# A change to a kernel

A Trainium2 kernel in Tile. Each change is traced through the code before it is run; then its result is given, and at the end why.

## The inputs

From the reference program:

~~~python
D_MODEL = 1024
BATCH = 1
SEQ = 256
DEPTH = 2
MIX_WIDTH = D_MODEL
MLA_HEADS = 8
MLA_V = (MIX_WIDTH // 2) // MLA_HEADS
MLA_NOPE = 64
MLA_ROPE = 32
MLA_Q_LORA = D_MODEL // 4
MLA_KV_LORA = D_MODEL // 8
FOX_HEADS = 8
FOX_HEAD_DIM = (MIX_WIDTH // 2) // FOX_HEADS
FOX_W = FOX_HEADS * FOX_HEAD_DIM
IN_SPLITS = (MLA_Q_LORA, MLA_KV_LORA, MLA_ROPE, FOX_W, FOX_W, FOX_W, FOX_HEADS)
IN_COLS = sum(IN_SPLITS)
Q_BLOCK = 128
ROPE_THETA = 10000.0
D_FF = D_MODEL * 7 // 2
N_EXPERTS = 8
TOP_K = 2
EPS = 1e-6
DEPTH_2 = 1
HEAD_DIM = 64
RWKV_HEADS = 8
RWKV_DIM = RWKV_HEADS * HEAD_DIM
LORA_W = 64
LORA_A = 64
LORA_G = 128
RWKV_COLS = 3 * RWKV_DIM + LORA_W + LORA_A + LORA_G
ATTN_PATTERNS = ((128, 1), (512, 4), (2048, 16))
ATTN_HEADS_PER_GROUP = 4
ATTN_HEADS = ATTN_HEADS_PER_GROUP * len(ATTN_PATTERNS)
ATTN_DIM = ATTN_HEADS * HEAD_DIM
ATTN_COLS = 3 * ATTN_DIM
ATTN_OUT_DIM = ATTN_HEADS_PER_GROUP * HEAD_DIM
ROT_DIM = HEAD_DIM // 4
ROPE_THETA_2 = 500000.0
def setup_inputs(seed=0):
    out = dict(first_inputs(seed))
    for name, value in second_inputs(seed + 1).items():
        if name != "x":
            out[name + "_2"] = value
    return out
def setup_inputs(seed=0):
    import zlib
    import numpy as np
    out = dict(_drawn_inputs(seed))
    spreads = {}
    factors = {'q_norm_g': 3.171,
     'norm1_g_2': 2.999,
     'a_gate0_2': 2.722,
     'gn_w_2': 25.458,
     'gn_b_2': 22.396,
     'q_norm_g_2': 6.99,
     'k_norm_g_2': 8.0,
     'b_merge_2': 6.474,
     'b_router_group_2': 33.715,
     'b_router_expert_2': 38.968,
     'norm2_g_2': 7.449}
    for name, (base, spread) in spreads.items():
        noise = np.random.default_rng([zlib.crc32(name.encode()), seed]).standard_normal(out[name].shape)
        drawn = base * np.exp(spread * noise) if base else spread * noise
        out[name] = jnp.asarray(drawn.astype(out[name].dtype))
    for name, factor in factors.items():
        out[name] = (out[name] * factor).astype(out[name].dtype)
    return out
~~~

## The kernel

This version passes the check below. Parts that the changes do not touch are left out, as marked.

~~~python
import math
from contextlib import ExitStack
import numpy as np
import concourse.bass as bass
import concourse.tile as tile
from concourse import mybir
FT = mybir.dt.float32
FR = mybir.dt.float32r
I32 = mybir.dt.int32
AF = mybir.ActivationFunctionType
OP = mybir.AluOpType
AX = mybir.AxisListType
# ... lines 13 to 130 left out
class Ring:
# ... lines 132 to 139 left out
    def pump(self, limit=None):
        while self.issued < len(self.queue) and self.issued != limit:
            src = [s for s in self.sources if s[2] < s[1] and (s[3] is None or self.issued < s[3])]
            if not src:
                break
            src = src[0]
            src[2] += 1
            view, parts = self.queue[self.issued]
            t = src[0].tile([P, src[4]], FT, tag="w", name=f"w{self.issued}")
            for dst, ap in parts:
                self.eng.dma_start(out=dst(t), in_=ap)
            self.live.append(view(t))
            self.held.append(src)
            self.issued += 1
    def get(self):
        self.pump()
        return self.live.pop(0)
    def free(self, n=1):
        for _ in range(n):
            self.held.pop(0)[2] -= 1
        self.pump()
class Kern:
    def __init__(self, tc, I, out, ctx):
        self.tc, self.nc, self.I, self.out, self.ctx = tc, tc.nc, I, out, ctx
        nc = self.nc
        self.const = ctx.enter_context(tc.tile_pool(name="const", bufs=1))
        self.ringp = ctx.enter_context(tc.tile_pool(name="ring", bufs=NRING))
        self.ring = Ring(nc, nc.sync)
        self.ring.add(self.ringp, NRING, width=4160)
    def c(self, name):
        for cat, t in ((CAT, "C"), (CAT1, "C1"), (CAT2, "C2"), (CAT3, "C3")):
            if name in cat:
                o, w = cat[name]
                return getattr(self, t)[:, o:o + w]
        raise KeyError(name)
    def colblocks(self, w, n0, n1, step=512):
        for a in range(n0, n1, step):
            b = min(a + step, n1)
            self.ring.plan(
                lambda t, k=w.shape[0] // P, n=b - a: t[:, :k * n].rearrange("p (c n) -> p c n", c=k),
                [(lambda t, k=w.shape[0] // P, n=b - a: t[:, :k * n].rearrange("p (c n) -> p c n", c=k),
                  w[:, a:b].rearrange("(c p) n -> p c n", p=P))])
    def rowblocks(self, w, k0, k1):
        n = w.shape[1]
        g = 4096 // n
        for a in range(k0, k1, g):
            b = min(a + g, k1)
            f = lambda t, k=b - a: t[:, :k * n].rearrange("p (c n) -> p c n", c=k)
            self.ring.plan(f, [(f, w[a * P:b * P, :].rearrange("(c p) n -> p c n", p=P))])
    def vector_rows(self, pool, eng, names, tag="vr"):
        rows = pool.tile([P, P], FT, name="vr", tag=tag, bufs=1)
        r, at = 0, []
        for name in names:
            a = self.I[name]
            k = int(np.prod(a.shape)) // P
            eng.dma_start(out=rows[r:r + k, :], in_=bass.AP(tensor=a.tensor, offset=a.offset, ap=[[P, k], [1, P]]))
            at.append((name, r, k, a.shape[0] if len(a.shape) > 1 else 1))
            r += k
        return rows, r, at
    def vector_cols(self, psum, rows, r, at, tag="vps"):
        cols = self.b1c.tile([P, r], FT, name="vc_" + at[0][0])
        ps = psum.tile([P, 512], FT, name="vps", tag=tag, bufs=1)
        self.nc.tensor.transpose(ps[:, :r], rows[:r, :], self.ident[:r, :r])
        self.nc.vector.tensor_copy(cols, ps[:, :r])
        for name, o, k, lead in at:
            k //= lead
            self.vec[name] = [cols[:, o + j * k:o + (j + 1) * k] for j in range(lead)]
    def setup_routers(self):
        nc, I = self.nc, self.I
        self.rw1 = self.b1c.tile([P, NC, 32], FT, name="rw1")
        nc.vector.memset(self.rw1, 0.0)
        nc.sync.dma_start(out=self.rw1[:, :, 0:8], in_=I["router_w"][0].rearrange("(c p) e -> p c e", p=P))
        self.rw2 = self.c2.tile([P, NC, 64], FT, name="rw2")
        nc.vector.memset(self.rw2, 0.0)
        nc.sync.dma_start(out=self.rw2[:, :, 0:4], in_=I["w_router_group_2"][0].rearrange("(c p) e -> p c e", p=P))
        nc.sync.dma_start(out=self.rw2[:, :, 4:36], in_=I["w_router_expert_2"][0].rearrange("(c p) e -> p c e", p=P))
        self.rb2 = self.c2.tile([P, 36], FT, name="rb2")
        for n, o, k in (("b_router_group_2", 0, 4), ("b_router_expert_2", 4, 32)):
            nc.sync.dma_start(out=self.rb2[:, o:o + k], in_=bass.AP(tensor=I[n].tensor, offset=I[n].offset,
                                                                      ap=[[0, P], [1, k]]))
    def start(self):
        nc, tc, I = self.nc, self.tc, self.I
        self.C = self.const.tile([P, CONST.shape[1]], FT, name="C")
        self.ident = self.c("ident")
        self.epst = self.const.tile([P, 1], FT, name="epst")
        nc.vector.memset(self.epst, EPS)
        self.dummy = self.const.tile([P, 1], FT, name="dummy")
        self.rst = self.const.tile([P, 2, T], FT, name="rst")
        self.vec = {}
        with tc.tile_pool(name="xld", bufs=2) as xp, tc.tile_pool(name="xps", bufs=2, space=PSUM) as pp:
            xs = [xp.tile([P, D], FT, name="x", tag="x") for t in range(NT)]
            nc.sync.dma_start(out=self.C, in_=I["_const"])
            first = self.vector_rows(xp, nc.sync, ["c", "attn_norm_g", "ada_b"])
            self.ring.pump(0)
            for t in range(NT):
# ... lines 235 to 241 stand in the diff
            scratch = xp.tile([P, 3, T], FT, tag="rs", name="rs", bufs=2)
            self.load_positions(nc.sync, I["positions"], scratch)
            self.rope2 = self.c2.tile([P, 2, T], FT, tag="rope2", name="rope2")
            scratch2 = xp.tile([P, 3, T], FT, tag="rs", name="rs", bufs=2)
            self.load_positions(nc.sync, I["positions_2"], scratch2)
            self.fb = self.b1d.tile([P, 2, 8], FT, name="fb")
            nc.sync.dma_start(out=self.fb, in_=bass.AP(
                tensor=I["fox_forget_b"].tensor, offset=I["fox_forget_b"].offset, ap=[[0, P], [1, 16]]))
            self.ring.pump()
            self.vector_cols(pp, *first)
            self.ada_prep()
            for t in range(NT):
                for c0 in range(0, NC, 4):
                    ps = pp.tile([P, 4, P], FT, name="xps", tag="xps")
                    for c in range(4):
                        nc.tensor.transpose(ps[:, c], xs[t][:, (c0 + c) * P:(c0 + c + 1) * P], self.ident)
                    nc.vector.tensor_copy(self.xT[:, c0:c0 + 4, t * P:(t + 1) * P], ps)
            self.vector_cols(pp, *second)
            self.rope_table(scratch, self.c("invf1"), self.c("sgn1"), self.rope1)
            self.rope_table(scratch2, self.c("invf2"), self.c("sgn2"), self.rope2)
    def stat(self, pool, ps, src, first, last, scale=1.0, tag="sq", bufs=2):
        sq = pool.tile([P, T], FT, tag=tag, name="sq", bufs=bufs)[:, :src.shape[-1]]
        self.nc.scalar.activation(sq, src, AF.Square, scale=scale)
        self.nc.tensor.matmul(ps, self.c("ones"), sq, start=first, stop=last)
    def stat_end(self, r, ps, n, eps):
        self.nc.scalar.activation(r, ps, AF.Sqrt, bias=eps, scale=1.0 / n)
        self.nc.vector.reciprocal(r, r)
    def rstd(self, pool, psum, chunks, n, eps, name, tag="n"):
        k = len(chunks)
        ps = psum.tile([P, 512], FT, tag=tag, name="rps", **({"bufs": 1} if tag == "n" else {}))[:, :T]
        for j, ch in enumerate(chunks):
            self.stat(pool, ps, ch, j == 0, j == k - 1)
        r = pool.tile([P, T], FT, tag="rstd", name=name, bufs=2)
        self.stat_end(r, ps, n, eps)
        return r
    def preload(self, func, after=None):
        if after is None:
            self.nc.scalar.activation(self.dummy, self.epst, func)
        else:
            self.nc.scalar.activation(self.dummy, after[:, 0:1], func, bias=self.epst, scale=0.0)
    def rms_mod(self, pool, g1, shift, r):
        nc = self.nc
        h = pool.tile([P, NC, T], FT, tag="h", name="h")
        for c in range(NC):
            nc.vector.scalar_tensor_tensor(h[:, c], self.xT[:, c], g1[:, c:c + 1], r, op0=OP.mult, op1=OP.mult)
            if shift is not None:
                nc.scalar.activation(h[:, c], h[:, c], AF.Identity, bias=shift[:, c:c + 1])
        return h
    def rms_mod_parts(self, pool, tmp, g1, shift, r):
        nc = self.nc
        hi, lo = self.pair(pool, [P, NC, T], "hs")
        for c in range(NC):
            t = tmp.tile([P, T], FT, tag="ht", name="ht", bufs=2)
            nc.vector.scalar_tensor_tensor(t, self.xT[:, c], g1[:, c:c + 1], r, op0=OP.mult, op1=OP.mult)
            nc.scalar.activation(hi[:, c], t, AF.Identity, bias=shift[:, c:c + 1])
            nc.vector.scalar_tensor_tensor(lo[:, c], t, shift[:, c:c + 1], hi[:, c].bitcast(FT),
                                           op0=OP.add, op1=OP.subtract)
        return hi, lo
    def pair(self, pool, shape, tag, bufs=1):
        return [pool.tile(shape, FR, tag=tag + x, name=tag + x, bufs=bufs) for x in "hl"]
    def split(self, hi, lo, src):
        self.nc.scalar.activation(hi, src, AF.Copy)
        self.nc.vector.tensor_tensor(lo, src, hi.bitcast(FT), op=OP.subtract)
    def split_w(self, pool, W, n0, m, bufs=4):
        K = W.shape[1]
        parts = [t[:, :K * m].rearrange("p (k m) -> p k m", k=K) for t in self.pair(pool, [P, 1024], "ws", bufs)]
        self.split(*parts, W[:, :, n0:n0 + m])
        return parts
    def product(self, ps, a, b, start, stop):
        pe = self.nc.tensor
        pe.matmul(ps, a[0], b[0], start=start, stop=False)
        pe.matmul(ps, a[0], b[1], start=False, stop=False)
        pe.matmul(ps, a[1], b[0], start=False, stop=stop)
    def gemm3(self, ps, w, h):
        K = w[0].shape[1]
        for k in range(K):
            self.product(ps, [x[:, k] for x in w], [x[:, k] for x in h], k == 0, k == K - 1)
    def gemm_t(self, ps, W, n0, m, h, ks=None):
        K = W.shape[1]
        for k in range(K):
            self.nc.tensor.matmul(ps, W[:, k, n0:n0 + m], h[:, k], start=(k == 0), stop=(k == K - 1))
    def ada_prep(self):
        nc = self.nc
        self.cpad = self.b1d.tile([P, NC, 32], FT, name="cpad")
        nc.vector.memset(self.cpad, 0.0)
        nc.scalar.activation(self.cpad[:, :, 0], self.vec["c"][0], AF.Silu)
        self.mod = [self.b1c.tile([P, 48], FT, name=f"mod{l}") for l in range(2)]
        self.g1 = [self.b1c.tile([P, 2, NC], FT, name=f"g1_{l}") for l in range(2)]
    def ada_step(self, l, j, pool, psum, tag="g"):
        nc = self.nc
        W = self.ring.get()
        ps = psum.tile([P, 512], FT, tag=tag, name="aps")
        for k in range(NC):
            for g in range(4):
                nc.tensor.matmul(ps[32 * g:32 * g + 32, :P], self.cpad[:, k], W[:, k, g * P:(g + 1) * P],
                                 start=(k == 0), stop=(k == NC - 1))
        self.ring.free()
        row = pool.tile([P, P], FT, tag="arow", name="arow")
        nc.scalar.activation(row, ps[:, :P], AF.Copy)
        ps2 = psum.tile([P, 512], FT, tag=tag, name="aps2")
        nc.tensor.transpose(ps2[:, :P], row, self.ident)
        self.ada_end(l, j, ps2[:, 0:P:32])
    def ada_sums(self, l, j, W, acc, k0, k1):
        vec = self.nc.vector
        for k in range(k0, k1):
            c = self.cpad[:, k, 0:1]
            if k:
                vec.scalar_tensor_tensor(acc, W[:, k], c, acc, op0=OP.mult, op1=OP.add)
            else:
                vec.tensor_scalar(acc, W[:, k], c, None, op0=OP.mult)
    def ada_sums_end(self, l, j, acc, pool, psum):
        nc = self.nc
        ps = psum.tile([P, 2, P], FT, tag="a", name="aps", bufs=1)
        for g in range(4):
            nc.tensor.matmul(ps[32 * g:32 * g + 32, 0], self.c("ones")[:, :32], acc[:, g * P:(g + 1) * P],
                             start=True, stop=True)
        row = pool.tile([P, P], FT, tag="arow", name="arow")
        nc.scalar.activation(row, ps[:, 0], AF.Copy)
        nc.tensor.transpose(ps[:, 1], row, self.ident)
        self.ada_end(l, j, ps[:, 1, 0:P:32])
    def ada_end(self, l, j, ps):
        nc = self.nc
        nc.vector.tensor_add(self.mod[l][:, 4 * j:4 * j + 4], ps, self.vec["ada_b"][l][:, 4 * j:4 * j + 4])
        for which, (sc, name) in enumerate(((1, "attn_norm_g"), (4, "ffn_norm_g"))):
            if j == 2 * sc + 1:
                nc.vector.scalar_tensor_tensor(self.g1[l][:, which], self.mod[l][:, 8 * sc:8 * sc + 8], 1.0,
                                               self.vec[name][l], op0=OP.add, op1=OP.mult)
    def load_positions(self, eng, positions, s):
        eng.dma_start(out=s[:, 0].bitcast(I32), in_=bass.AP(
            tensor=positions.tensor, offset=positions.offset, ap=[[0, P], [1, T]]))
    def rope_table(self, s, invf, sgn, out):
        nc = self.nc
        pi, ang, k = s[:, 0].bitcast(I32), s[:, 1], s[:, 2]
        nc.vector.tensor_copy(k, pi)
        nc.vector.tensor_scalar(ang, k, invf, None, op0=OP.mult)
        nc.vector.tensor_scalar(k, ang, 1.0 / TWO_PI, None, op0=OP.mult)
        nc.vector.tensor_scalar(k, k, ROUND, None, op0=OP.add)
        nc.vector.tensor_scalar(k, k, -ROUND, None, op0=OP.add)
        nc.vector.scalar_tensor_tensor(ang, k, -PI_A, ang, op0=OP.mult, op1=OP.add)
        nc.vector.scalar_tensor_tensor(ang, k, -PI_B, ang, op0=OP.mult, op1=OP.add)
        nc.vector.tensor_scalar(ang, ang, 3.1415925, -3.1415925, op0=OP.min, op1=OP.max)
        nc.scalar.activation(out[:, 1], ang, AF.Sin)
        nc.scalar.activation(k, ang, AF.Sin, scale=0.5)
        nc.vector.tensor_mul(k, k, k)
        nc.vector.tensor_scalar(out[:, 0], k, -2.0, 1.0, op0=OP.mult, op1=OP.add)
        nc.vector.tensor_scalar(out[:, 1], out[:, 1], sgn, None, op0=OP.mult)
def _spread(n, what):
    m = len(what)
    return {i: what[i * m // n] for i in range(n) if i * m // n != (i + 1) * m // n}
class Block1(Kern):
    ADA0 = 2, 3, 0, 1
    def plan_mixer(self, l, fill):
        I = self.I
        w = I["w_in"][l]
        self.colblocks(w, 0, 416, 416)
        self.ring.plan(
            lambda t: (t[:, :1536].rearrange("p (c n) -> p c n", c=2), t[:, 1536:2560]),
            [(lambda t: t[:, :1536].rearrange("p (c n) -> p c n", c=2),
              I["w_uq"][l].rearrange("(c p) n -> p c n", p=P)),
# ... lines 401 to 411 stand in the diff
        dst = self.pair(pool, [P, 4, T], "on")
        for j in range(4):
            o = pool.tile([P, T], FT, tag="ht", name="on", bufs=2)
            nc.vector.scalar_tensor_tensor(o, src[:, j], g[:, j:j + 1], r, op0=OP.mult, op1=OP.mult)
            self.split(dst[0][:, j], dst[1][:, j], o)
        return dst
    def mixer(self, l, pool, keep, psum, fill):
        nc, ring = self.nc, self.ring
        act, vec, pool_e, pe = nc.scalar, nc.vector, nc.gpsimd, nc.tensor
        mod = self.mod[l]
        def mm(shape, name, tag="sc", bufs=2):
            return psum.tile(shape, FT, tag=tag, name=name, bufs=bufs)
        def g(shape, name):
            return psum.tile(shape, FT, tag="g", name=name)
        if l == 0:
            ps = psum.tile([P, 512], FT, tag="n", name="rps", bufs=1)[:, :T]
            for c in range(NC):
                self.stat(keep, ps, self.xT[:, c], c == 0, c == NC - 1)
            self.stat_end(self.rst[:, 0], ps, D, self.epst)
        hs = self.rms_mod_parts(pool, keep, self.g1[l][:, 0], mod[:, 0:8], self.rst[:, 0])
        WA = ring.get()
        krs = pool.tile([P, NC, 64], FT, tag="kw", name="krs")
        vec.tensor_copy(krs[:, :, 0:32], WA[:, :, 384:416])
        vec.tensor_copy(krs[:, :, 32:48], WA[:, :, 400:416])
        vec.tensor_copy(krs[:, :, 48:64], WA[:, :, 384:400])
        pa, pb = g([P, 2, T], "pa"), g([P, 2, T], "pb")
        for m in range(3):
            self.gemm3((pa[:, m] if m < 2 else pb[:, 0]), self.split_w(keep, WA, m * P, P, 2), hs)
        self.gemm3(pb[:64, 1], self.split_w(keep, krs, 0, 64, 2), hs)
        ring.free()
        c3 = pool.tile([P, 3, T], FT, tag="c3", name="c3")
        act.activation(c3[:, 0:2], pa, AF.Copy)
        act.activation(c3[:, 2], pb[:, 0], AF.Copy)
        cos, sin = self.rope1[:, 0], self.rope1[:, 1]
        kr = pool.tile([P, 2, T], FT, tag="rt", name="kr")[:32]
        vec.tensor_mul(kr[:, 0], pb[0:32, 1], cos[0:32])
        vec.tensor_mul(kr[:, 1], pb[32:64, 1], sin[32:64])
        vec.tensor_add(kr[:, 0], kr[:, 0], kr[:, 1])
        k96 = pool.tile([96, 8, T], FT, tag="k96", name="k96")
        pool_e.tensor_copy(k96[64:96], kr[:, 0, None, :].to_broadcast([32, 8, T]))
        WQ, WKV = ring.get()
        wq8 = WQ.rearrange("p c (h n) -> p c h n", h=8)
        wkv8 = WKV.rearrange("p (h n) -> p h n", h=8)
        qw = pool.tile([P, 2, 1024], FT, tag="qw", name="qw")
        kw = pool.tile([P, 512], FT, tag="kw", name="kw")
        v4 = lambda k, o, n: qw[:, k, o:o + 8 * n].rearrange("p (h n) -> p h n", h=8)
        for k in range(2):
            sw = v4(k, 256, 32)
            vec.tensor_copy(v4(k, 0, 32), wq8[:, k, :, 64:96])
            vec.tensor_copy(sw[:, :, 0:16], wq8[:, k, :, 80:96])
            vec.tensor_copy(sw[:, :, 16:32], wq8[:, k, :, 64:80])
            vec.tensor_copy(v4(k, 512, 64), wq8[:, k, :, 0:64])
        vec.tensor_copy(kw.rearrange("p (h n) -> p h n", h=8), wkv8[:, :, 0:64])
        rq = self.rstd(keep, psum, [c3[:, 0], c3[:, 1]], 256, self.epst, "rq")
        rk = self.rstd(keep, psum, [c3[:, 2]], 128, self.epst, "rk")
        for j in range(3):
            gn = self.vec["q_norm_g"][l][:, j:j + 1] if j < 2 else self.vec["kv_norm_g"][l]
            vec.scalar_tensor_tensor(c3[:, j], c3[:, j], gn, rq if j < 2 else rk, op0=OP.mult, op1=OP.mult)
        q96 = pool.tile([96, 8, T], FT, tag="q96", name="q96")
        for gr in range(2):
            rt = pool.tile([P, 2, T], FT, tag="rt", name="rt")
            px = mm([P, 2, T], "px")
            for i in range(2):
                for k in range(2):
                    o = 256 * i + P * gr
                    pe.matmul(px[:, i], qw[:, k, o:o + P], c3[:, k], start=(k == 0), stop=(k == 1))
            vec.tensor_mul(rt[:, 0], px[:, 0], cos)
            vec.tensor_mul(rt[:, 1], px[:, 1], sin)
            for j in range(4):
                b = slice(32 * j, 32 * j + 32)
                vec.tensor_add(q96[64:96, 4 * gr + j], rt[b, 0], rt[b, 1])
        for hp in range(4):
            pn = mm([P, 2, T], "pn")
            for k in range(2):
                pe.matmul(pn[:, 0], qw[:, k, 512 + P * hp:512 + P * hp + P], c3[:, k], start=(k == 0), stop=(k == 1))
            pe.matmul(pn[:, 1], kw[:, P * hp:P * hp + P], c3[:, 2], start=True, stop=True)
            for j in range(2):
                act.activation(q96[0:64, 2 * hp + j], pn[64 * j:64 * j + 64, 0], AF.Copy)
                vec.tensor_copy(k96[0:64, 2 * hp + j], pn[64 * j:64 * j + 64, 1])
        vm = pool.tile([P, NT, 512], FT, tag="vm", name="vm")
        for t in range(NT):
            pv = mm([P, 512], "pv")
            pe.matmul(pv, c3[:, 2, t * P:(t + 1) * P], wkv8[:, :, 64:128], start=True, stop=True)
            act.activation(vm[:, t], pv, AF.Copy)
        ring.free()
        fill(1)
        cm = self.c("causal")
        parts = ((0, P, 0, P), (P, 384, P, T))
        def attend(score, V, scale, name, between=lambda: None):
            oT = pool.tile([P, 4, T], FT, tag="oT", name="oT")
            for hp in range(4):
                s = pool.tile([P, 2, 384], FT, tag="s", name="s", bufs=3)
                mx = pool.tile([P, 4, 2, 2], FT, tag="mx", name="mx", bufs=4)
                for j in range(2):
                    ps = mm([P, 512], "sc")
                    for i, (o0, o1, q0, k1) in enumerate(parts):
                        score(ps, 2 * hp + j, o0, o1, q0, k1)
                        vec.tensor_tensor_reduce(s[:, j, o0:o1], ps[:, o0:o1], cm[:, T - k1:], 1.0, NEG,
                                                 op0=OP.add, op1=OP.max, accum_out=mx[:, 0, j, i:i + 1])
                vec.tensor_scalar(mx[:, 1], mx[:, 0], -scale, None, op0=OP.mult)
                for j in range(2):
                    for i, (o0, o1, q0, k1) in enumerate(parts):
                        act.activation(s[:, j, o0:o1], s[:, j, o0:o1], AF.Exp, bias=mx[:, 1, j, i:i + 1], scale=scale,
                                       accum_out=mx[:, 2, j, i:i + 1])
                vec.reciprocal(mx[:, 3], mx[:, 2])
                po = mm([P, 512], "po", "po", 1)
                for j in range(2):
                    hh, b = 2 * hp + j, 64 * j
                    for i, (o0, o1, q0, k1) in enumerate(parts):
                        vec.tensor_scalar(s[:, j, o0:o1], s[:, j, o0:o1], mx[:, 3, j, i:i + 1], None, op0=OP.mult)
                    pt = mm([P, 512], "pt", "pt")
                    for q in range(3):
                        pe.transpose(pt[:, q * P:(q + 1) * P], s[:, j, q * P:(q + 1) * P], self.ident)
                    pT = pool.tile([P, 384], FT, tag="pT", name="pT", bufs=3)
                    (act.copy if j else vec.tensor_copy)(pT, pt[:, :384])
                    pe.matmul(po[b:b + 64, :T], V[:, 0, hh * 64:hh * 64 + 64], pT[:, 0:T], start=True, stop=False,
                              skip_group_check=True)
                    pe.matmul(po[b:b + 64, P:T], V[:, 1, hh * 64:hh * 64 + 64], pT[:, T:384], start=False, stop=True,
                              skip_group_check=True)
                act.copy(oT[:, hp], po[:, :T])
            between()
            return self.out_norm(keep, psum, oT, self.vec[name][l])
        def mla(ps, i, o0, o1, q0, k1):
            pe.matmul(ps[:, o0:o1], q96[:, i, q0:q0 + P], k96[:, i, 0:k1], start=True, stop=True)
        on = attend(mla, vm, 96.0 ** -0.5, "mla_out_g")
        sel = self.c("sel8")[0:8, 0:8, None].to_broadcast([8, 8, T])
        qf = pool.tile([104, 8, T], FT, tag="qw", name="qf")
        kf = pool.tile([104, 8, T], FT, tag="kf", name="kf")
        pool_e.memset(kf[64:96], 0.0)
        pool_e.memset(kf[96:104], 1.0)
        pool_e.memset(qf[64:96], 0.0)
        pool_e.tensor_copy(qf[64:72], sel)
        for dst in (qf, kf):
            W = ring.get()
            for m in range(4):
                ps = g([P, 512], "fps")
                self.gemm3(ps[:, :T], self.split_w(keep, W, m * P, P, 2), hs)
# ... lines 549 to 555 stand in the diff
        w = self.split_w(keep, W, 512, 8, 2)
        for t in range(NT):
            for k in range(NC):
                self.product(pl[:, t], [x[:, k, t * P:(t + 1) * P] for x in hs], [x[:, k] for x in w],
                             k == 0, k == NC - 1)
        pv = [g([P, 512], "fv") for _ in range(NT)]
        for k0 in range(0, NC, 2):
            w = self.split_w(keep, W[:, k0:k0 + 2], 0, 512, 2)
            for k in range(2):
                for t in range(NT):
                    self.product(pv[t], [x[:, k0 + k, t * P:(t + 1) * P] for x in hs], [x[:, k] for x in w],
                                 k0 + k == 0, k0 + k == NC - 1)
# ... lines 568 to 574 stand in the diff
        vec.scalar_tensor_tensor(z[:, 1], z[:, 0], -1.0, z[:, 0], op0=OP.mult, op1=OP.max)
        act.activation(z[:, 1], z[:, 1], AF.Exp, scale=-1.0)
        act.activation(z[:, 1], z[:, 1], AF.Ln, bias=1.0)
        vec.scalar_tensor_tensor(z[:, 2], z[:, 0], 0.0, z[:, 1], op0=OP.min, op1=OP.subtract)
        lf = z[:, 2].rearrange("p (t h) -> p t h", t=NT)
        pf = psum.tile([P, 512], FT, tag="n", name="pf", bufs=1)
        pe.matmul(pf[:8, :T], lf[:, 0], self.c("tri1"), start=True, stop=False, skip_group_check=True)
        pe.matmul(pf[:8, P:T], lf[:, 1], self.c("tri1")[:, :P], start=False, stop=True, skip_group_check=True)
        f8 = keep.tile([P, T], FT, tag="ht", name="f8", bufs=2)[:8]
        act.activation(f8, pf[:8, :T], AF.Copy, scale=8.0)
        vec.tensor_mul(qf[96:104], f8[:, None, :].to_broadcast([8, 8, T]), sel)
        act.activation(kf[64:72], pf[:8, None, :T].to_broadcast([8, 8, T]), AF.Copy, scale=-8.0)
        def fox(ps, i, o0, o1, q0, k1):
            pe.matmul(ps[:, o0:o1], qf[:, i, q0:q0 + P], kf[:, i, 0:k1], start=True, stop=True)
        on = attend(fox, vf, 0.125, "fox_out_g", lambda: self.mixer_out(l, on, keep, psum))
        return on
    def mixer_end(self, l, on, pool, psum):
        ps = psum.tile([P, 512], FT, tag="n", name="rps", bufs=1)[:, :T]
        self.mixer_out(l, on, pool, psum, ps)
        self.stat_end(self.rst[:, 0], ps, D, self.epst)
    def residual(self, ps, c, g, tok=slice(0, T)):
        x = self.xT[:, c, tok]
        self.nc.vector.scalar_tensor_tensor(x, ps, g[:, c:c + 1], x, op0=OP.mult, op1=OP.add)
    def mixer_out(self, l, on, pool, psum, sums=None):
        W = self.ring.get()
        for c in range(NC):
            ps = psum.tile([P, 512], FT, tag="g", name="wo")
            self.gemm3(ps[:, :T], self.split_w(pool, W, c * P, P, 2), on)
            self.residual(ps[:, :T], c, self.mod[l][:, 16:24])
            if sums is not None and c:
                self.stat(pool, sums, self.xT[:, c - 1], c == 1, False)
        self.ring.free()
        if sums is not None:
            self.stat(pool, sums, self.xT[:, NC - 1], False, True)
    DONE = 10
    ADA = _spread(21, [divmod(j, 12) for j in range(DONE, 24)])
    def plan_ffn(self, fill):
        I = self.I
        f = lambda t: t[:, :4096].rearrange("p (i c n) -> p i c n", i=2, c=NC)
        for n in range(14):
            self.ring.plan(f, [(lambda t, i=i: f(t)[:, i],
                                I[w][0, :, 256 * n:256 * n + 256].rearrange("(c p) n -> p c n", p=P))
                               for i, w in enumerate(("dense_w_gate", "dense_w_up"))])
            fill(n)
        for n in range(7):
            self.rowblocks(I["dense_w_down"][0], 4 * n, 4 * n + 4)
            fill(14 + n)
    def ffn(self, l, hs, psum, pool):
        nc, pe = self.nc, self.nc.tensor
        def ada(i):
            if i not in self.ADA:
                yield
                yield
                return
            W = self.ring.get()
            acc = pool.tile([P, D], FT, tag="y", name="acc")[:, :512]
            self.ada_sums(*self.ADA[i], W, acc, 0, 4)
            yield
            self.ada_sums(*self.ADA[i], W, acc, 4, NC)
            self.ada_sums_end(*self.ADA[i], acc, pool, psum)
            self.ring.free()
            yield
        hid = self.pair(pool, [P, 28, T], "hid")
        for n in range(14):
            W = self.ring.get()
            more = ada(n)
            for m in range(2):
                f = 2 * n + m
                pg = psum.tile([P, 512], FT, tag="g", name="pg")
                for i in range(2):
                    self.gemm3(pg[:, i * T:(i + 1) * T], self.split_w(pool, W[:, i], m * P, P), hs)
                sg = pool.tile([P, 2, T], FT, tag="sg", name="sg", bufs=2)
                nc.scalar.activation(sg[:, 0], pg[:, :T], AF.Silu)
                nc.vector.tensor_mul(sg[:, 1], sg[:, 0], pg[:, T:])
                self.split(hid[0][:, f], hid[1][:, f], sg[:, 1])
                if m:
                    self.ring.free()
                next(more)
        self.preload(AF.Sqrt, hid[0][:, 27].bitcast(FT))
        acc = [psum.tile([P, 512], FT, tag="acc", name=f"acc{i}", bufs=4) for i in range(4)]
        for n in range(7):
            W = self.ring.get()
            ws = [self.split_w(pool, W[:, k:k + 1], 0, D, 4) for k in range(4)]
            def down(k, t):
                f = 4 * n + k
                for o in range(2):
                    self.product(acc[2 * t + o], [x[:, f, t * P:(t + 1) * P] for x in hid],
                                 [x[:, 0, 512 * o:512 * o + 512] for x in ws[k]], f == 0, f == 27)
            more = ada(14 + n)
            for i in range(8):
                down(*((i // 2, i % 2) if n < 6 else (i % 4, i // 4)))
                if i == 7:
                    self.ring.free()
                if i % 4 == 3:
                    next(more)
        sums = psum.tile([P, 512], FT, tag="n", name="rps", bufs=1)
        for t in range(NT):
            tok = slice(t * P, (t + 1) * P)
            y = pool.tile([P, D], FT, tag="y", name="y")
            for o in range(2):
                (nc.scalar.copy if o else nc.vector.tensor_copy)(y[:, 512 * o:512 * o + 512], acc[2 * t + o])
            for c0 in range(0, NC, 4):
                ps = psum.tile([P, 4, P], FT, tag="g", name="yt")
                for c in range(4):
                    pe.transpose(ps[:, c], y[:, (c0 + c) * P:(c0 + c + 1) * P], self.ident)
                for c in range(4):
                    self.residual(ps[:, c], c0 + c, self.mod[l][:, 40:48], tok)
            for c in range(NC):
                self.stat(pool, sums[:, tok], self.xT[:, c, tok], c == 0, c == NC - 1)
        self.stat_end(self.rst[:, 0], sums[:, :T], D, self.epst)
    def plan_block1(self):
        I = self.I
        def ada(l, j, end=12):
            js = iter(range(j, end))
            def fill(n):
                for _, j in zip(range(n), js):
                    self.colblocks(I["ada_w"][l], 512 * j, 512 * j + 512)
            return fill
# ... lines 693 to 700 left out
        self.plan_mixer(0, ada(0, 4, self.DONE))
# ... lines 702 to 705 left out
    def block1_dense(self, ring1=lambda: None):
        tc = self.tc
        def ada(l, j, pool, psum, end=12, tag="g"):
            js = iter(range(j, end))
            def fill(n):
                for _, j in zip(range(n), js):
                    self.ada_step(l, j, pool, psum, tag)
            return fill
        def mix(l):
            with tc.tile_pool(name="b1", bufs=1) as keep, tc.tile_pool(name="ps1", bufs=2, space=PSUM) as psum:
                with tc.tile_pool(name="b1a", bufs=1) as pool:
# ... lines 717 to 719 left out
                    on = self.mixer(l, pool, keep, psum, (lambda n: None) if l else ada(0, 4, pool, psum, self.DONE))
# ... lines 721 to 812 left out
        tc, ring = self.tc, self.ring
# ... lines 814 to 1140 left out
        nc, tc, ring = self.nc, self.tc, self.ring
# ... lines 1142 to 1404 left out
        nc, tc, ring = self.nc, self.tc, self.ring
# ... lines 1406 to 1503 left out
        nc, ring = self.nc, self.ring
# ... lines 1505 to 1514 left out
        nc, vec, ring = self.nc, self.nc.vector, self.ring
# ... lines 1516 to 1609 left out
        tc, ring = self.tc, self.ring
# ... lines 1611 to 1742 left out
def program(tc, I, out):
    with ExitStack() as ctx:
# ... lines 1745 to 1754 left out
        with ExitStack() as C2:
            K.c2 = C2.enter_context(tc.tile_pool(name="c2", bufs=1, side="right"))
            with tc.tile_pool(name="b1c", bufs=1) as K.b1c:
                with ExitStack() as X:
                    K.ring.add(X.enter_context(tc.tile_pool(name="ringx", bufs=2, side="right")), 2, n1, True, 4160)
                    def ring1():
                        K.ring.add(X.enter_context(tc.tile_pool(name="ringy", bufs=3, side="right")), 3, n1)
                        K.ring.pump()
# ... lines 1763 to 1800 left out
~~~

## The check

Each version is built for the chip and then run in the instruction-level simulator with its race detector on. The run must end, and the outputs must be finite and agree with the reference within bounds. A version can fail by a data race, a semaphore race, a deadlock, NaN or inf, wrong values, a read of memory that it has not written, or a refusal by the build. The simulator fills memory that was never written with NaN and refuses most reads of bytes that still belong to an earlier tile. Tile gives a tile its slot at its first write; tiles of one tag take their slots in the order in which the code first writes them, while other ready work may be reordered; a deadlock over slots is found when the kernel is built.

## Change 1, to the kernel above

~~~diff
--- before.py
+++ after.py
@@ -235,7 +235,7 @@
                 nc.sync.dma_start(out=xs[t], in_=I["x"][0, t * P:(t + 1) * P, :])
             second = self.vector_rows(xp, nc.sync, [
                 "ffn_norm_g", "final_norm_g", "q_norm_g", "kv_norm_g", "mla_out_g", "fox_out_g"], "vr2")
-            self.ring.pump(1)
+            self.ring.pump(0)
             self.C1 = self.b1d.tile([P, CONST1.shape[1]], FT, name="C1")
             nc.sync.dma_start(out=self.C1, in_=I["_const1"])
             self.rope1 = self.b1d.tile([P, 2, T], FT, name="rope1")
@@ -401,11 +401,11 @@
              (lambda t: t[:, 1536:2560], I["w_ukv"][l])])
         fill(1)
         self.colblocks(w, 416, 928)
-        fill(1)
+        fill(2)
         self.colblocks(w, 928, 1440)
-        fill(1)
+        fill(2)
         self.colblocks(w, 1440, 1960, 520)
-        fill(3)
+        fill(2)
     def out_norm(self, pool, psum, src, g):
         nc = self.nc
         r = self.rstd(pool, psum, [src[:, j] for j in range(4)], 512, self.epst, "ro")
@@ -549,7 +549,7 @@
                 act.activation(dst[0:64, 2 * m], ps[0:64, :T], AF.Copy)
                 vec.tensor_copy(dst[0:64, 2 * m + 1], ps[64:128, :T])
             ring.free()
-            fill(1)
+            fill(2)
         W = ring.get()
         vf = pool.tile([P, NT, 512], FT, tag="vf", name="vf")
         pl = psum.tile([P, NT, 8], FT, tag="n", name="pl", bufs=1)
@@ -568,7 +568,7 @@
         for t in range(NT):
             act.activation(vf[:, t], pv[t], AF.Copy)
         ring.free()
-        fill(3)
+        fill(2)
         z = pool.tile([P, 3, NT * 8], FT, tag="fz", name="fz")
         zz = z[:, 0].rearrange("p (t h) -> p t h", t=NT)
         vec.tensor_add(zz, pl, self.fb[:, l, None, :].to_broadcast([P, NT, 8]))
~~~

### Trace

1. The hunks in order.
   - `start`: `self.ring.pump(1)` becomes `self.ring.pump(0)`. It touches the time at which ring entry w0 is issued on the sync queue, tag "w".
   - `plan_mixer`: the four fills go from 1, 1, 1, 1 and 3 to 1, 2, 2, 2, counted below. Ring queue order is touched.
   - `mixer`, loop `for dst in (qf, kf)`: `fill(1)` becomes `fill(2)`. This touches ring gets, PSUM tag "g", and `arow`.
   - `mixer`, after `vf`: `fill(3)` becomes `fill(2)`. Same buffers.

2. The pump. `while self.issued < len(self.queue) and self.issued != limit` with limit 0 and issued 0 stops at once. An earlier `self.ring.pump(0)` already stands above it and does the same. With limit 1 the old code issued w0 before `C1`. Now w0 waits for the later `self.ring.pump()`, with no limit, before `vector_cols`. Could `issued` already be above 0, so that `!= 0` never stops? Then the earlier `pump(0)` would have drained all free slots in the old code too, and the new call would find no source with `s[2] < s[1]`, breaking. Either way the call ends.

3. Does anything read w0 between the two calls? Between them stand DMA loads of `C1`, positions and `fb`, and tile declarations; none calls `ring.get()`. And `get` itself calls `self.pump()` first. The bytes of w0 come by `dma_start` on the same ring tile, so Tile orders the reader after it. The move changes only time.

4. Plan order for `plan_mixer(0, ada(0, 4, self.DONE))`. The iterator covers j = 4..9, six entries. Printed fills, old: after w_uq/w_ukv 1, after 416:928 1, after 928:1440 1, after 1440:1960 3; total 6. New: 1, 2, 2, 2; total 7, one more than six items. New queue: WA, WQ/WKV, ada4, Wq, ada5, ada6, Wk, ada7, ada8, Wv, ada9.

5. Does `zip(range(n), js)` misbehave at the end? In the last `fill(2)`, range gives 0, js gives 9; range gives 1, js is exhausted, loop ends. One entry is planned. In earlier fills range is exhausted first, and since range is the first iterator, js loses no item. So fill(1) takes 4, fill(2) takes 5, 6, then 7, 8, then 9.

6. Consumer order in `mixer` for l = 0, with `ada(0, 4, pool, psum, self.DONE)`, the same zip. `WA = ring.get()`, `WQ, WKV = ring.get()`, `ring.free()`, `fill(1)` → ada4. Loop trip qf: get Wq, free, `fill(2)` → ada5, ada6. Trip kf: get Wk, free, `fill(2)` → ada7, ada8. Then get Wv, free, `fill(2)` → ada9. This equals the queue, entry by entry. Then `attend` for fox calls `between`, so `mixer_out` gets the next planned entry: w_o. Counts are even at 11 before it.

7. For l = 1 the consumer is `lambda n: None`, which ignores n. The plan for l = 1 is in the omitted lines; the printed plan call for layer 0 is the only one seen. A no-op fill matches a no-op plan whatever the counts.

8. Ring slots: each `ada_step` does one `get` and one `free`, each before the next get. At `fill(2)` in the loop Wq is freed already. One entry is held at a time, so a deadlock over tag "w" has no cycle to form: the oldest entry is always the one consumed next.

9. PSUM tag "g" with 2 slots (`bufs=2` of ps1): `ada_step` takes `aps`, then `aps2`. In the loop all `fps` tiles have been copied out by `act.activation(dst[0:64, 2 * m]...)` and `vec.tensor_copy`. Two steps back to back rotate aps, aps2, aps, aps2; each third needs aps of step one read by `act.activation(row, ps[:, :P], AF.Copy)`, which precedes in the code. After the loop `pv` takes two "g" tiles, both open at once; ada8's aps2 is read by `ada_end` before. No pending reader lies later in code order.

10. `arow` in `pool` bufs=1: the row of ada6 is written after the transpose of ada5 read it; Tile orders the write behind that read, and the transpose needs nothing later.

11. Data need: when are the modulations used? `ada_end` for j = 4, 5 writes `mod[:, 16:24]`, read by `mixer_out`. Now j=4 comes at the first fill and 5 in trip qf; earlier or equal to before. j = 6..9 give mod 24:40, `g1` at `j == 2 * sc + 1` = 9 for the ffn, read after the mixer. ada9 still runs before fox attention, and all six are done. `ada_end` for j = 9 reads `mod[:, 32:40]`, written by ada8 and 9: in order.

12. `self.ADA` for the ffn starts at DONE = 10, unchanged, so the rest of the queue lines up.

13. Forecast: the change regroups six ada entries identically on both sides. The riskiest new access is the second `ada_step` in each trip, closed by `self.ring.free()` and the `aps`/`arow` reads preceding the next writes. A pass is expected.

Verdict before the run: it passes the check (chance of passing: 95 in 100).

### Result

The version passed the check.

## Why change 1 passed

A near version read memory that it had not written, or went out of bounds:

~~~text
RuntimeError: Attempt to read data for sbuf tensor g1_0_132 (id: 29) accessed memory that's uninitialized
~~~

From that version to this one:

~~~diff
--- before.py
+++ after.py
@@ -236,5 +236,5 @@
             second = self.vector_rows(xp, nc.sync, [
                 "ffn_norm_g", "final_norm_g", "q_norm_g", "kv_norm_g", "mla_out_g", "fox_out_g"], "vr2")
-            self.ring.pump(1)
+            self.ring.pump(0)
             self.C1 = self.b1d.tile([P, CONST1.shape[1]], FT, name="C1")
             nc.sync.dma_start(out=self.C1, in_=I["_const1"])
@@ -402,9 +402,9 @@
         fill(1)
         self.colblocks(w, 416, 928)
-        fill(1)
+        fill(2)
         self.colblocks(w, 928, 1440)
-        fill(1)
+        fill(2)
         self.colblocks(w, 1440, 1960, 520)
-        fill(1)
+        fill(2)
     def out_norm(self, pool, psum, src, g):
         nc = self.nc
@@ -550,5 +550,5 @@
                 vec.tensor_copy(dst[0:64, 2 * m + 1], ps[64:128, :T])
             ring.free()
-            fill(1)
+            fill(2)
         W = ring.get()
         vf = pool.tile([P, NT, 512], FT, tag="vf", name="vf")
@@ -569,5 +569,5 @@
             act.activation(vf[:, t], pv[t], AF.Copy)
         ring.free()
-        fill(1)
+        fill(2)
         z = pool.tile([P, 3, NT * 8], FT, tag="fz", name="fz")
         zz = z[:, 0].rearrange("p (t h) -> p t h", t=NT)
@@ -607,5 +607,5 @@
         if sums is not None:
             self.stat(pool, sums, self.xT[:, NC - 1], False, True)
-    DONE = 8
+    DONE = 10
     ADA = _spread(21, [divmod(j, 12) for j in range(DONE, 24)])
     def plan_ffn(self, fill):
~~~

The edit could most easily have broken at the ring's ada entries. `js = iter(range(j, end))` with `self.DONE` at 10 gives j = 4 to 9. `if j == 2 * sc + 1` with sc = 4 writes `self.g1[l][:, 1]` only at j = 9, so that step must run in the mixer, before `self.ADA` takes over at j = 10.

The new fills ask for 1, 2, 2, 2 in both `plan_mixer` and `mixer`. Their sum, 7, covers the six entries, and the last `zip` stops when `js` runs out. Both sides put 4, then 5 and 6, then 7 and 8, then 9 at the same places, so each `get` takes its own entry.

In the near version `DONE` is 8 and the fills sum to 4, so only 4 to 7 run in the mixer. Steps 8 and 9 fall to `ADA`, inside `ffn`. The message names `g1_0`, layer 0's tile; the reader is likely the ffn's modulation, whose call is left out. `DONE = 10` and fills summing to at least six are both needed; either alone is not run.

The ordering of `g1` comes from the code, the refusal of unwritten reads from the message.

On a chip. No chip run of this version is shown, and a pass in the simulator leaves that open.

The trace in hindsight. The forecast was right. Step 11 decided it, with the counts of steps 4 to 6: `g1` for the ffn is written at j = 9, inside the mixer, and all six entries are done.

Step 1 is false: "the four fills go from 1, 1, 1, 1 and 3" lists five values. `plan_mixer` had 1, 1, 1, 3, as step 4 recounts, summing to 6.

Left-out lines carry "read after the mixer" in step 11, the entry "w_o" in step 6, and layer 1's plan in step 7. The near message supports the first. The pass settles, for the simulator, the doubts over ring order, the "g" slots and `arow`. Step 13 names the doubled `ada_step` as the riskiest access; the total against `DONE` was the nearer risk.

To carry over. When side work is regrouped between fill points, check that producer and consumer counts still cover every entry at the same places, and that the entry writing a later-read tile (here j = 9 for `g1`) runs before that read.
